# Moving the sum-of-squares accumulation of the later blocks from the vector engine to GpSimd

A Trainium2 kernel in raw Bass, reviewed for correctness before it was run.

## The reference

~~~python
import math
import jax
import jax.numpy as jnp
from jax import lax
import numpy as np
D_MODEL = 1024
BATCH = 1
SEQ = 2048
DEPTH = 1
DEC_BATCH = 8
DEC_SEQ = 4
PAST_LEN = 16384
PAGE_SIZE = 128
D_MIX = D_MODEL
CONV_CH = D_MIX // 2
CONV_WIDTH = 31
CONV_GROUPS = 4
MLSTM_HEADS = 4
MLSTM_WIDTH = D_MIX - CONV_CH
MLSTM_HEAD_DIM = MLSTM_WIDTH // MLSTM_HEADS
MLSTM_CHUNK = 64
D_FF = ((8 * D_MODEL // 3 + 127) // 128) * 128
FFN_CONV_WIDTH = 3
PLE_DIM = 256
EPS = 1e-6
OFF_Q = 2 * CONV_CH
OFF_K = OFF_Q + MLSTM_WIDTH
OFF_V = OFF_K + MLSTM_WIDTH
OFF_O = OFF_V + MLSTM_WIDTH
OFF_I = OFF_O + MLSTM_WIDTH
OFF_F = OFF_I + MLSTM_HEADS
IN_COLS = OFF_F + MLSTM_HEADS
kernel_name = "hymba_conformer_mlstm_convffn_step"
def rmsnorm(x, g):
    xf = x.astype(jnp.float32)
    y = xf * lax.rsqrt(jnp.mean(xf * xf, axis=-1, keepdims=True) + EPS)
    return (y * g.astype(jnp.float32)).astype(x.dtype)
def group_layernorm(x, g, b, groups):
    shp = x.shape
    xf = x.astype(jnp.float32).reshape(*shp[:-1], groups, shp[-1] // groups)
    mu = jnp.mean(xf, axis=-1, keepdims=True)
    var = jnp.mean(jnp.square(xf - mu), axis=-1, keepdims=True)
    y = ((xf - mu) * lax.rsqrt(var + EPS)).reshape(shp)
    return (y * g.astype(jnp.float32) + b.astype(jnp.float32)).astype(x.dtype)
def causal_dwconv(u, buf, w, b):
    width = w.shape[0]
    u_ext = jnp.concatenate([buf.astype(u.dtype), u], axis=1)
    y = lax.conv_general_dilated(
        u_ext, w[:, None, :].astype(u.dtype), window_strides=(1,), padding="VALID",
        dimension_numbers=("NWC", "WIO", "NWC"), feature_group_count=u.shape[-1])
    new_buf = u_ext[:, u_ext.shape[1] - (width - 1):]
    return y + b.astype(u.dtype), new_buf
def mlstm_chunkwise(q, k, v, i_pre, f_pre, C0, n0, m0):
    B, S, H, DH = q.shape
    L = math.gcd(S, MLSTM_CHUNK)
    NC = S // L
    def to_chunks(a):
        return jnp.swapaxes(a.reshape(B, NC, L, *a.shape[2:]), 0, 1)
    log_f = jax.nn.log_sigmoid(f_pre)
    causal = jnp.tril(jnp.ones((L, L), dtype=bool))
    def step(carry, inp):
        C, n, m = carry
        qc, kc, vc, ic, lfc = inp
        bcum = jnp.swapaxes(jnp.cumsum(lfc, axis=1), 1, 2)
        ih = jnp.swapaxes(ic, 1, 2)
        d = bcum[:, :, :, None] - bcum[:, :, None, :] + ih[:, :, None, :]
        d = jnp.where(causal, d, -jnp.inf)
        inter = bcum + m[:, :, None]
        m_t = jnp.maximum(inter, jnp.max(d, axis=-1))
        w_intra = jnp.exp(d - m_t[..., None])
        w_inter = jnp.exp(inter - m_t)
        s = jnp.einsum("blhd,bshd->bhls", qc, kc) * w_intra
        num = (jnp.einsum("bhls,bshe->bhle", s, vc)
               + jnp.einsum("blhd,bhde->bhle", qc, C) * w_inter[..., None])
        den = jnp.sum(s, axis=-1) + jnp.einsum("blhd,bhd->bhl", qc, n) * w_inter
        h = num / jnp.maximum(jnp.abs(den), jnp.exp(-m_t))[..., None]
        b_last = bcum[:, :, -1]
        g = b_last[..., None] - bcum + ih
        m_new = jnp.maximum(b_last + m, jnp.max(g, axis=-1))
        decay = jnp.exp(b_last + m - m_new)
        ws = jnp.exp(g - m_new[..., None])
        C_new = decay[..., None, None] * C + jnp.einsum("bhs,bshd,bshe->bhde", ws, kc, vc)
        n_new = decay[..., None] * n + jnp.einsum("bhs,bshd->bhd", ws, kc)
        return (C_new, n_new, m_new), jnp.swapaxes(h, 1, 2)
    (C1, n1, m1), hs = lax.scan(
        step, (C0, n0, m0),
        (to_chunks(q), to_chunks(k), to_chunks(v), to_chunks(i_pre), to_chunks(log_f)))
    h = jnp.swapaxes(hs, 0, 1).reshape(B, S, H, DH)
    return h, C1, n1, m1
def trunk_layer(x, p, conv_buf, C0, n0, m0, ffn_buf,
                g_mix_pre, w_in, b_igate, b_fgate, w_conv_mix, b_conv_mix, g_conv_norm,
                b_conv_norm, g_mlstm_norm, w_out, g_mix_post, g_ffn_pre, w_up, w_conv_ffn,
                b_conv_ffn, w_down, g_ffn_post, g_ple, w_ple, w_ple_gate):
    B, S, _ = x.shape
    f32 = jnp.float32
    h = rmsnorm(x, g_mix_pre)
    z = h @ w_in
    a = z[..., :CONV_CH] * jax.nn.sigmoid(z[..., CONV_CH:OFF_Q])
    a, conv_buf_new = causal_dwconv(a, conv_buf, w_conv_mix, b_conv_mix)
    a = jax.nn.silu(group_layernorm(a, g_conv_norm, b_conv_norm, CONV_GROUPS))
    def heads(t):
        return t.reshape(B, S, MLSTM_HEADS, MLSTM_HEAD_DIM).astype(f32)
    q = heads(z[..., OFF_Q:OFF_K]) * (MLSTM_HEAD_DIM ** -0.5)
    k = heads(z[..., OFF_K:OFF_V])
    v = heads(z[..., OFF_V:OFF_O])
    i_pre = z[..., OFF_I:OFF_F].astype(f32) + b_igate.astype(f32)
    f_pre = z[..., OFF_F:IN_COLS].astype(f32) + b_fgate.astype(f32)
    hm, C1, n1, m1 = mlstm_chunkwise(q, k, v, i_pre, f_pre,
                                     C0.astype(f32), n0.astype(f32), m0.astype(f32))
    mu = jnp.mean(hm, axis=-1, keepdims=True)
    var = jnp.mean(jnp.square(hm - mu), axis=-1, keepdims=True)
    hm = ((hm - mu) * lax.rsqrt(var + EPS)).reshape(B, S, MLSTM_WIDTH) * g_mlstm_norm.astype(f32)
    hm = (hm * jax.nn.sigmoid(z[..., OFF_O:OFF_I].astype(f32))).astype(x.dtype)
    mix = jnp.concatenate([a, hm], axis=-1) @ w_out
    x = x + rmsnorm(mix, g_mix_post)
    up = rmsnorm(x, g_ffn_pre) @ w_up
    up, ffn_buf_new = causal_dwconv(up, ffn_buf, w_conv_ffn, b_conv_ffn)
    f = jax.nn.gelu(up[..., :D_FF], approximate=True) * up[..., D_FF:]
    x = x + rmsnorm(f @ w_down, g_ffn_post)
    x = x + (p @ w_ple) * jax.nn.sigmoid(rmsnorm(x, g_ple) @ w_ple_gate)
    return (x, conv_buf_new, C1.astype(C0.dtype), n1.astype(n0.dtype), m1.astype(m0.dtype),
            ffn_buf_new)
def setup_inputs(seed: int = 0) -> dict:
    key = jax.random.key(seed)
    ks = jax.random.split(key, 32)
    nrm = jax.random.normal
    f32 = jnp.float32
    def gain(kk, n):
        return 1.0 + 0.05 * nrm(kk, (DEPTH, n), f32)
    return {
        "x_prompt": nrm(ks[0], (BATCH, SEQ, D_MODEL), f32),
        "x_sample": nrm(ks[1], (DEC_BATCH, DEC_SEQ, D_MODEL), f32),
        "p_prompt": nrm(ks[2], (DEPTH, BATCH, SEQ, PLE_DIM), f32),
        "p_sample": nrm(ks[3], (DEPTH, DEC_BATCH, DEC_SEQ, PLE_DIM), f32),
        "state_conv_mix": 0.5 * nrm(ks[4], (DEPTH, DEC_BATCH, CONV_WIDTH - 1, CONV_CH), f32),
        "state_mlstm_C": 0.3 * nrm(ks[5], (DEPTH, DEC_BATCH, MLSTM_HEADS, MLSTM_HEAD_DIM, MLSTM_HEAD_DIM), f32),
        "state_mlstm_n": 0.5 * jnp.abs(nrm(ks[6], (DEPTH, DEC_BATCH, MLSTM_HEADS, MLSTM_HEAD_DIM), f32)),
        "state_mlstm_m": nrm(ks[7], (DEPTH, DEC_BATCH, MLSTM_HEADS), f32),
        "state_conv_ffn": nrm(ks[8], (DEPTH, DEC_BATCH, FFN_CONV_WIDTH - 1, 2 * D_FF), f32),
        "g_mix_pre": gain(ks[9], D_MODEL),
        "w_in": nrm(ks[10], (DEPTH, D_MODEL, IN_COLS), f32) * D_MODEL ** -0.5,
        "b_igate": 0.1 * nrm(ks[11], (DEPTH, MLSTM_HEADS), f32),
        "b_fgate": 3.0 + 0.5 * nrm(ks[12], (DEPTH, MLSTM_HEADS), f32),
        "w_conv_mix": nrm(ks[13], (DEPTH, CONV_WIDTH, CONV_CH), f32) * CONV_WIDTH ** -0.5,
        "b_conv_mix": 0.02 * nrm(ks[14], (DEPTH, CONV_CH), f32),
        "g_conv_norm": gain(ks[15], CONV_CH),
        "b_conv_norm": 0.02 * nrm(ks[16], (DEPTH, CONV_CH), f32),
        "g_mlstm_norm": gain(ks[17], MLSTM_WIDTH),
        "w_out": nrm(ks[18], (DEPTH, D_MIX, D_MODEL), f32) * D_MIX ** -0.5,
        "g_mix_post": gain(ks[19], D_MODEL),
        "g_ffn_pre": gain(ks[20], D_MODEL),
        "w_up": nrm(ks[21], (DEPTH, D_MODEL, 2 * D_FF), f32) * D_MODEL ** -0.5,
        "w_conv_ffn": nrm(ks[22], (DEPTH, FFN_CONV_WIDTH, 2 * D_FF), f32) * FFN_CONV_WIDTH ** -0.5,
        "b_conv_ffn": 0.02 * nrm(ks[23], (DEPTH, 2 * D_FF), f32),
        "w_down": nrm(ks[24], (DEPTH, D_FF, D_MODEL), f32) * D_FF ** -0.5,
        "g_ffn_post": gain(ks[25], D_MODEL),
        "g_ple": gain(ks[26], D_MODEL),
        "w_ple": nrm(ks[27], (DEPTH, PLE_DIM, D_MODEL), f32) * PLE_DIM ** -0.5,
        "w_ple_gate": nrm(ks[28], (DEPTH, D_MODEL, D_MODEL), f32) * D_MODEL ** -0.5,
    }
def reference(x_prompt, x_sample, p_prompt, p_sample, state_conv_mix, state_mlstm_C,
              state_mlstm_n, state_mlstm_m, state_conv_ffn,
              g_mix_pre, w_in, b_igate, b_fgate, w_conv_mix, b_conv_mix, g_conv_norm,
              b_conv_norm, g_mlstm_norm, w_out, g_mix_post, g_ffn_pre, w_up, w_conv_ffn,
              b_conv_ffn, w_down, g_ffn_post, g_ple, w_ple, w_ple_gate):
    bp = x_prompt.shape[0]
    st_dtype = state_mlstm_C.dtype
    zc = jnp.zeros((bp, CONV_WIDTH - 1, CONV_CH), x_prompt.dtype)
    zC = jnp.zeros((bp, MLSTM_HEADS, MLSTM_HEAD_DIM, MLSTM_HEAD_DIM), st_dtype)
    zn = jnp.zeros((bp, MLSTM_HEADS, MLSTM_HEAD_DIM), st_dtype)
    zm = jnp.zeros((bp, MLSTM_HEADS), st_dtype)
    zf = jnp.zeros((bp, FFN_CONV_WIDTH - 1, 2 * D_FF), x_prompt.dtype)
    xp, xs = x_prompt, x_sample
    pc, pC, pn, pm, pf = [], [], [], [], []
    sc, sC, sn, sm, sf = [], [], [], [], []
    for l in range(DEPTH):
        params = (g_mix_pre[l], w_in[l], b_igate[l], b_fgate[l], w_conv_mix[l], b_conv_mix[l],
                  g_conv_norm[l], b_conv_norm[l], g_mlstm_norm[l], w_out[l], g_mix_post[l],
                  g_ffn_pre[l], w_up[l], w_conv_ffn[l], b_conv_ffn[l], w_down[l], g_ffn_post[l],
                  g_ple[l], w_ple[l], w_ple_gate[l])
        xp, c1, C1, n1, m1, f1 = trunk_layer(xp, p_prompt[l], zc, zC, zn, zm, zf, *params)
        pc.append(c1); pC.append(C1); pn.append(n1); pm.append(m1); pf.append(f1)
        xs, c2, C2, n2, m2, f2 = trunk_layer(
            xs, p_sample[l], state_conv_mix[l], state_mlstm_C[l], state_mlstm_n[l],
            state_mlstm_m[l], state_conv_ffn[l], *params)
        sc.append(c2); sC.append(C2); sn.append(n2); sm.append(m2); sf.append(f2)
    conv_mix_prompt = jnp.stack(pc)
    mlstm_C_prompt = jnp.stack(pC)
    mlstm_n_prompt = jnp.stack(pn)
    mlstm_m_prompt = jnp.stack(pm)
    conv_ffn_prompt = jnp.stack(pf)
    conv_mix_sample = jnp.stack(sc)
    mlstm_C_sample = jnp.stack(sC)
    mlstm_n_sample = jnp.stack(sn)
    mlstm_m_sample = jnp.stack(sm)
    conv_ffn_sample = jnp.stack(sf)
    return (xp, xs, conv_mix_prompt, mlstm_C_prompt, mlstm_n_prompt, mlstm_m_prompt,
            conv_ffn_prompt, conv_mix_sample, mlstm_C_sample, mlstm_n_sample, mlstm_m_sample,
            conv_ffn_sample)
_drawn_inputs = setup_inputs
def setup_inputs(seed=0):
    import zlib
    import numpy as np
    out = dict(_drawn_inputs(seed))
    spreads = {}
    factors = {'b_conv_mix': 2.679, 'b_conv_norm': 4.698, 'b_conv_ffn': 3.649, 'g_ple': 23.189}
    for name, (base, spread) in spreads.items():
        noise = np.random.default_rng([zlib.crc32(name.encode()), seed]).standard_normal(out[name].shape)
        drawn = base * np.exp(spread * noise) if base else spread * noise
        out[name] = jnp.asarray(drawn.astype(out[name].dtype))
    for name, factor in factors.items():
        out[name] = (out[name] * factor).astype(out[name].dtype)
    return out
~~~

## The kernel before

This version passed the check below.

Parts that the change does not touch are left out, as marked.

~~~python
from contextlib import ExitStack
import numpy as np
import concourse.bass as bass
from concourse import mybir
ALU = mybir.AluOpType
ACT = mybir.ActivationFunctionType
F32 = mybir.dt.float32
F32R = mybir.dt.float32r
BF16 = mybir.dt.bfloat16
P = 128
D = 1024
KD = D // P
SEQ, DEC_B, DEC_S = 2048, 8, 4
SAMP = DEC_B * DEC_S
TOK = SEQ + SAMP
NBLK = 5
T = TOK // NBLK
TP = T - SAMP
NCH = 4
GATES = 36
LC = T // NCH
LL = TP // NCH
CW = 31
CT = 4
H = 4
DF = 2816
FT = DF // P
FH = FT // 2
PLE = 2
EPS = 1e-6
E1 = P + 1
GROUPS = 108
UNITS = 108
FRONT = 12
EARLY = 8
LATE = FRONT - EARLY
G_OUT, G_EARLY = 24, 32
RAW = 2
RING = 3
FIN = [("ple", i) for i in range(KD)] + [("gate", i) for i in range(KD)]
# ... lines 41 to 53 left out
AT = {last: Places(last) for last in (False, True)}
# ... lines 55 to 73 left out
USED_UP = {last: used_up(last) for last in (False, True)}
# ... lines 75 to 90 left out
UNIT_ENDS = {last: unit_ends(last) for last in (False, True)}
PARTS = len(UNIT_ENDS[False][1])
SPLITS = UNITS
W_EARLY, W_LATE, W_FIN = 86, 94, 98
SPLIT_UNITS = [u for u in range(FRONT + UNITS)
               if not G_EARLY <= u < G_EARLY + EARLY and not AT[False].u_next <= u < AT[False].u_fin]
SPLIT_NTH = {u: r for r, u in enumerate(SPLIT_UNITS)}
assert len(SPLIT_UNITS) == SPLITS
SPLIT_ON_VECTOR = [SPLIT_NTH[u + RING] for first in (AT[False].u_dna, AT[False].u_dnb) for u in range(first, first + FH)
# ... lines 100 to 116 left out
def stores_before(u):
    return sum(split_at(r) % RING == u % RING and split_at(r) < u for r in range(SPLITS))
def stores_until(row):
    u = row - W_EARLY
    return u % RING, sum(v % RING == u % RING for v in range(u + 1))
VEC = {}
# ... lines 123 to 128 left out
NVEC = _at
MIX = [("g", 12), ("g", 13), ("rows", 0), ("g", 14), ("A", 0), ("g", 15), ("B", 0), ("g", 16), ("C", 0),
# ... lines 131 to 133 left out
BATCHES = ((0, 1, 2, 3), (4, 5, 6), (7,))
# ... lines 135 to 141 left out
def hymba_layer(nc, t):
    ctx = ExitStack()
    with ctx:
        def sb(name, shape, dt=F32):
            return ctx.enter_context(nc.sbuf_tensor(name, shape, dt))
        def signal(name, per, ring=0, unit=1):
            return Signal(ctx.enter_context(nc.semaphore(name)), per, ring, unit)
        with nc.sbuf_tensor("f_split", [P, FH, 2, T], F32R) as f:
# ... lines 150 to 185 left out
        wv_dec_b = mix_room[:, 1680 + DEC_B * E1:1680 + (DEC_B + 2) * E1].rearrange("p (b e) -> p b e", e=E1)
        sq = temp_room[:, 0:4 * T].rearrange("p (r t) -> p r t", r=4)
        hf = temp_room[:, 4 * T:8 * T].rearrange("p (r t) -> p r t", r=4)
        h_tok = temp_room[:, 0:H * 5 * E1].rearrange("p (h c e) -> p h c e", h=H, e=E1)
# ... lines 190 to 196 left out
        ple_t = out
        sq_sum = mix_room[:, 5 * T:6 * T]
        sig_t = mix_room[:, 4 * T:6 * T].rearrange("p (r t) -> p r t", r=2)
        qkv_tiles = qkv[:, :, :, :].rearrange("p r n t -> p (r n) t")
# ... lines 201 to 226 left out
        proj = [ctx.enter_context(nc.psum_tensor(f"proj{i}", [P, 512], F32)) for i in range(2)]
        m0, m1, m2, m3, m4, m5 = (ctx.enter_context(nc.psum_tensor(f"m{i}", [P, 512], F32)) for i in range(6))
# ... lines 229 to 244 left out
        s_evac = signal("s_evac", GROUPS, ring=2)
        s_sq = signal("s_sq", 40)
        s_squse = signal("s_squse", 40, ring=4)
        s_total = signal("s_total", 5)
        s_std = signal("s_std", 5)
        s_rstd = signal("s_rstd", 5)
# ... lines 251 to 286 left out
        s_cnew = signal("s_cnew", 0)
        s_cout = signal("s_cout", 0, unit=16)
        s_fext = signal("s_fext", FT)
        s_fconv = signal("s_fconv", FT, ring=2)
# ... lines 291 to 304 left out
        w_kept = nc.dram_tensor("w_kept", [UNITS, P, 2 * KD * P], F32, kind="Internal").ap()
# ... lines 306 to 310 left out
        def _(sp):
# ... lines 312 to 333 left out
            def used(blk, last, u):
                back = UNITS if u < FRONT else 0
                ends, parts, _ = UNIT_ENDS[last and not back]
                if u + back in parts:
                    sp.wait_ge(s_part.sem, s_part.done(blk, parts[u] + 1))
                else:
                    sp.wait_ge(s_proj.sem, s_proj.done(blk, ends[u + back][0] - back + 1))
            def load_split(blk, last, u):
                used(blk, last, u - RING)
                sp.dma_start(w[:, u % RING, :, :].bitcast(F32).rearrange("p s e -> p (s e)"), w_kept[source_of(u, last)]).then_inc(
                    s_w[u % RING].sem, 16)
            for r in range(RAW):
                load_raw(r)
            for name, home in late_homes.items():
                sp.dma_start(home, t["consts"][name]).then_inc(s_late.sem, 16)
            for r in range(RAW, SPLITS):
                load_raw(r)
                keep(r - RAW)
                for u in range(split_at(r - RAW) + 1, split_at(r - RAW + 1)):
                    kept(u)
                    slot, stores = stores_until(source_of(u, False))
                    sp.wait_ge(s_kept[slot].sem, 16 * stores)
                    load_split(0, False, u)
            for r in range(SPLITS - RAW, SPLITS):
                keep(r)
            for u in range(FRONT + UNITS, FRONT + UNITS + RING):
                kept(u)
            with sp.Fori(1, NBLK - 1) as blk:
                for u in range(FRONT, FRONT + UNITS):
                    load_split(blk, False, u)
            for u in range(FRONT, UNITS):
                load_split(NBLK - 1, True, u)
            sp.wait_ge(s_fin.sem, s_fin.done(NBLK - 1, KD))
            ends = [(t["conv_mix_p"], a_ext[:, :, TP:TP + CW - 1]), (t["conv_mix_s"], a_dec[:, :, :, DEC_S:]),
                    (t["c_p"], c_carry[:, :, :]), (t["m_out"], m_row[:, 1:T + 1]),
                    (t["up_p"], up_tail[:, :, :, :]), (t["up_s"], up_dec[:, :, :, :, :])]
            for dst, src in ends:
                sp.dma_start(dst, src).then_inc(s_end.sem, 16)
            sp.wait_ge(s_end.sem, 16 * len(ends))
            sp.wait_ge(s_yout.sem, s_yout.done(NBLK - 1, 1))
            sp.wait_ge(s_cout.sem, 16 * H)
        @block.gpsimd
        def _(pool):
            def low_part(n, r):
                slot = split_at(r) % RING
                pool.wait_ge(s_hi.sem, n + 1)
                nc.gpsimd.tensor_tensor(w[:, slot, 1, :], w_raw[:, r % RAW, :], w[:, slot, 0, :].bitcast(F32),
                                        ALU.subtract).then_inc(s_w[slot].sem, 16)
            for r in range(SPLITS):
                if r not in SPLIT_ON_VECTOR:
                    low_part(r, r)
        @block.tensor
        def _(pe):
            mm = nc.tensor.matmul
            pe.sem_inc(s_squse.sem, s_squse.ring)
            pe.wait_ge(s_setup.sem, SETUP)
            def split_product(dst, w_hi, w_lo, a_hi, a_lo, first, last):
                mm(dst, w_hi, a_hi, start=first, stop=False)
                mm(dst, w_hi, a_lo, start=False, stop=False)
                return mm(dst, w_lo, a_hi, start=False, stop=last)
            def group(blk, last, g, act, ready=None, part=None, then=None):
                    blocks = blocks_of(g, last)
                    if part is None or part[0] == 0:
                        pe.wait_ge(s_evac.sem, s_evac.free(blk, g))
                    seen = None if part is None or part[0] == 0 else blocks[part[0] - 1][0]
                    for n in range(*(part or (0, len(blocks)))):
                        u, b = blocks[n]
                        if u != seen:
                            pe.wait_ge(s_w[u % RING].sem, s_w[u % RING].done(blk, u // RING + 1))
                            seen = u
                        if ready:
                            ready(n)
                        cols = slice(b * P, b * P + P)
                        ins = split_product(proj[g % 2][:, 0:T], w[:, u % RING, 0, cols], w[:, u % RING, 1, cols],
                                            act[:, n, 0, :], act[:, n, 1, :], n == 0, n == len(blocks) - 1)
                        if (g, n) in UNIT_ENDS[last][2]:
                            ins.then_inc(s_part.sem, 1)
                        if n == len(blocks) - 1:
                            ins.then_inc(s_proj.sem, 1)
                        elif not last and g == G_EARLY + EARLY - 1:
                            ins.then_inc(s_hread.sem, 1)
                        if then and n in then:
                            then[n]()
            def norm_total(blk, n, sums=m4):
                pe.wait_ge(s_squse.sem, s_squse.done(blk, 8 * n + 8))
                for c in range(NCH):
                    ins = mm(sums[0:LC, c:c + 1], sq_sum[:, c * LC:(c + 1) * LC], ones[:, 0:1], start=(c == 0),
                             stop=True, skip_group_check=True)
                ins.then_inc(s_total.sem, 1)
            def norm_spread(blk, n, bank=m3):
                    pe.wait_ge(s_rstd.sem, s_rstd.done(blk, n + 1))
                    for c in range(NCH):
                        ins = nc.tensor.transpose(bank[:, c * LC:(c + 1) * LC], rstd[0:LC, c:c + 1].to_broadcast((LC, P)),
                                                  ident[0:LC, 0:LC])
                    ins.then_inc(s_rb.sem, 1)
            def gates(then=None):
                    for k in range(KD):
                        ins = split_product(m0[0:GATES, 0:T], wg[:, 0, k, :], wg[:, 1, k, :], h[:, k, 0, :], h[:, k, 1, :],
                                            k == 0, k == KD - 1)
                        if k == KD - 1:
                            ins.then_inc(s_gates.sem, 1)
                        if then and k in then:
                            then[k]()
            def two_groups(blk, last, g, act, ready):
# ... lines 438 to 447 left out
            def program(blk, last):
                L = LL if last else LC
# ... lines 450 to 467 left out
                def mix_to_features(i):
# ... lines 469 to 471 left out
                    for n in range(NCH):
# ... lines 473 to 475 left out
                        else:
                            ins = nc.tensor.transpose(m5[:, n * L:(n + 1) * L], h_tok[0:L, i - 4, n, 0:P],
                                                      ident[0:L, 0:L])
                    if i >= CT and last:
                        ins = nc.tensor.transpose(m5[:, TP:T], h_tok[0:SAMP, i - 4, 4, 0:P], ident[0:SAMP, 0:SAMP])
                    ins.then_inc(s_t2.sem, 1)
# ... lines 482 to 537 left out
                for what, i in MIX:
                    if what == "g":
                        turn = {17: conv_to_tokens, 20: mix_to_features}.get(i)
                        group(blk, last, i, h, then=turn and {2 * c: (lambda c=c: turn(c)) for c in range(CT)})
                    elif what == "half":
                        group(blk, last, G_OUT + i, f, wait_mix if i == 0 else None, (0, CT))
                    elif what == "more":
                        group(blk, last, G_OUT + i, f, wait_mix if i == 0 else None, (CT, KD - 1))
                    elif what == "rows":
                        row_columns()
                    elif what == "T2" and i > 0:
                        for k in BATCHES[i]:
                            mix_to_features(k)
# ... lines 551 to 558 left out
                at = AT[last]
                n_next, n_mix, n_ffn, n_post, n_ple = (None, 1, 2, 3, 4) if last else (1, 2, 3, 4, 5)
                m_next, m_ffn, m_again, m_ple = (None, 1, None, 2) if last else (1, 2, 3, 4)
                def spread_of(n):
# ... lines 563 to 565 left out
                for i in range(KD):
                    then = None
                    if not last and i == 2:
                        then = {5: lambda: norm_total(blk, n_next, sums=m5)}
                    elif not last and i == 3:
                        then = {2: lambda: norm_spread(blk, n_next, bank=m2)}
                    group(blk, last, G_OUT + i, f, wait_mix if i == 0 else None, (KD - 1, KD) if i < 2 else None, then)
                if last:
# ... lines 574 to 601 left out
                for n, (kind, i) in enumerate(FIN):
                    if kind == "ple":
                        group(blk, last, at.g_fin + n, f[:, KD:KD + PLE])
                        if i == 0 and not last:
                            norm_spread(blk, n_ple)
                        elif i == KD - 1 and last:
                            norm_total(blk, n_ple)
                            norm_spread(blk, n_ple)
                    elif i == 0:
                        two_groups(blk, last, at.g_fin + n, f, wait_h(m_ple))
                    elif i > 1:
                        group(blk, last, at.g_fin + n, f)
            for blk in range(NBLK):
                program(blk, blk == NBLK - 1)
        @block.scalar
        def _(act):
# ... lines 618 to 638 left out
            def square(blk, n, i, src):
                act.wait_ge(s_squse.sem, s_squse.free(blk, 8 * n + i))
                fn(sq[:, i % 4, :], src, ACT.Square).then_inc(s_sq.sem, 1)
            def root(blk, n, sums=m4, total=None):
                act.wait_ge(s_total.sem, s_total.done(blk, total))
                fn(std[0:LC, :], sums[0:LC, 0:NCH], ACT.Sqrt, bias=eps[0:LC, :], scale=1.0 / D).then_inc(s_std.sem, 1)
            def high_h(blk, nth, m, i, dst, src):
# ... lines 646 to 692 left out
            def program(blk, last, split=False):
                L = LL if last else LC
                at = AT[last]
                n_next, n_mix, n_ffn, n_post, n_ple = (None, 1, 2, 3, 4) if last else (1, 2, 3, 4, 5)
                hf_next, hf_ffn, hf_ple = (None, 1, 2) if last else (1, 2, 3)
                m_next, m_ffn, m_again, m_ple = (None, 1, None, 2) if last else (1, 2, 3, 4)
# ... lines 699 to 720 left out
                def batch_root(batch):
                    n = len(BATCHES[batch]) * (NCH + (1 if batch and last else 0))
                    act.wait_ge(s_lnvar.sem, s_lnvar.done(blk, batch + 1))
                    fn(ln_std[0:LC, 0:n], ln_mv[0:LC, 0:n, 1], ACT.Sqrt, bias=eps[0:LC, :]).then_inc(s_lnstd.sem, 1)
# ... lines 725 to 734 left out
                def head_a(i):
                    act.wait_ge(s_a.sem, s_a.done(blk, i + 1))
                    if last:
                        if i:
                            act.wait_ge(s_cout.sem, 16 * i)
                        act.dma_start(c_dec, t["c_dec"][i]).then_inc(s_cin.sem, 16)
                        fn(wexp[0:SAMP, TP:T], m0[0:SAMP, TP:T], ACT.Exp, bias=wcol[0:SAMP, 4, i:i + 1])
# ... lines 742 to 751 left out
                def head_c(i):
# ... lines 753 to 756 left out
                    ins.then_inc(s_inter.sem, 1)
                    if i == H - 1 and not last:
                        act.dma_start(x_next_b, t["x"][blk + 1, :, 4:8]).then_inc(s_xnb.sem, 16)
                        act.wait_ge(s_xna.sem, s_xna.done(blk, 2))
                        for k in range(4):
                            square(blk, n_next, k, x_next(k))
                    if last:
                        act.wait_ge(s_dec.sem, i + 1)
                        fn(inter[0:SAMP, 4, :], m1[0:SAMP, E1:2 * E1], ACT.Copy,
                           scale=winter[0:SAMP, 4, i:i + 1]).then_inc(s_decint.sem, 1)
                        act.wait_ge(s_cnew.sem, i + 1)
                        act.dma_start(t["c_s"][i], c_dec).then_inc(s_cout.sem, 16)
                for what, i in MIX:
                    if what == "g":
# ... lines 771 to 778 left out
                    elif what == "T1":
                        conv_tokens()
                    elif what == "T2" and i == 0:
                        conv_features()
                    elif what == "T2":
# ... lines 784 to 791 left out
                if not last:
                    act.wait_ge(s_xnb.sem, s_xnb.done(blk, 2))
                    for k in range(4, KD):
                        square(blk, n_next, k, x_next(k))
                for i in range(KD):
                    src = projected(blk, G_OUT + i)
# ... lines 798 to 801 left out
                    if not last:
                        if i == 1:
                            root(blk, n_next, m5, 2)
                        elif i in (2, 3):
                            for k in range(4 * i - 8, 4 * i - 4):
# ... lines 807 to 822 left out
                act.dma_start(p_raw, t["p"][blk]).then_inc(s_p.sem, 16)
                root(blk, n_mix, total=2 if last else 3)
                front(0)
                ffn_squares([0])
# ... lines 827 to 831 left out
                ffn_squares(range(6, KD))
                root(blk, n_ffn, total=3 if last else 4)
                front(4)
                front(5)
# ... lines 836 to 839 left out
                def up_pair(j, g):
# ... lines 841 to 847 left out
                    for n in range(2):
# ... lines 849 to 855 left out
                        split_next(blk, split, g + n)
                        if n == 0 and j % FH:
                            gelu(j - 1)
                def gelu(j):
# ... lines 860 to 865 left out
                for half, (up, down) in enumerate(((at.g_upa, at.g_dna), (at.g_upb, at.g_dnb))):
# ... lines 867 to 877 left out
                    for i in range(KD):
# ... lines 879 to 886 left out
                        split_next(blk, split, down + i)
                        if not last and i in (1, 2):
                            for k in range(4 * i - 4, 4 * i):
                                high_h(blk, None, m_again, k, h, x_next(k))
# ... lines 891 to 903 left out
                def finish(n):
# ... lines 905 to 913 left out
                    split_next(blk, split, at.g_fin + n)
                root(blk, n_post, total=4 if last else 5)
                front(EARLY)
                act.wait_ge(s_p.sem, s_p.done(blk, 1))
                fn(f[:, KD:KD + PLE, 0, :], p_raw, ACT.Copy).then_inc(s_phi.sem, 1)
                if last:
                    for i in range(KD):
                        ple_squares([i])
                        finish(i)
                    root(blk, n_ple, total=5)
                    ple_high(range(KD))
                else:
# ... lines 926 to 931 left out
                    ple_squares([7])
                    root(blk, n_ple, total=6)
                    for i in range(KD):
                        finish(i)
# ... lines 936 to 942 left out
                                  x[:, 4 * half:4 * half + 4, :]).then_inc(s_yout.sem, 16)
            program(0, False, split=True)
            for blk in range(1, NBLK - 1):
                program(blk, False)
            program(NBLK - 1, True)
        @block.vector
        def _(dve):
            v = nc.vector
            dve.sem_inc(s_gluuse.sem, s_gluuse.ring)
            dve.sem_inc(s_fconv.sem, s_fconv.ring)
            for dst, value in ((a_ext[:, :, T:], 0.0), (m_row[:, :], 0.0), (c_carry[:, :, :], 0.0),
                               (up_tail[:, :, :, :], 0.0), (stack[:, :], 0.0), (ones[:, :], 1.0), (eps, EPS),
                               (ln_mv, 0.0), (small[0:H, 72:84], 0.0)):
                v.memset(dst, value).then_inc(s_setup.sem, 1)
            dve.wait_ge(s_const.sem, 16 * n_const)
            dve.wait_ge(s_setup.sem, SETUP)
            def late_setup():
                dve.wait_ge(s_late.sem, 16 * n_late)
                v.tensor_copy(ident_b[:, :], ident[:, :]).then_inc(s_ready.sem, 1)
                v.tensor_copy(mask_b[:, :, :], out_room[:, 0:2 * T].rearrange("p (n t) -> p n t", n=2)).then_inc(s_ready.sem, 1)
                dve.wait_ge(s_gate_hi.sem, 1)
                v.tensor_tensor(wg[:, 1, :, :], w_gates[:, :, 0:GATES], wg[:, 0, :, :].bitcast(F32),
                                ALU.subtract).then_inc(s_ready.sem, 1)
            def program(blk, last, next_last=False, first=False, opening=False):
                L = LL if last else LC
                step = [0]
                at = AT[last]
                n_next, n_mix, n_ffn, n_post, n_ple = (None, 1, 2, 3, 4) if last else (1, 2, 3, 4, 5)
                hf_next, hf_ffn, hf_ple = (None, 1, 2) if last else (1, 2, 3)
                m_next, m_ffn, m_again, m_ple = (None, 1, None, 2) if last else (1, 2, 3, 4)
                before = 0 if first else STEPS_FIRST + (0 if opening else STEPS_OPENING) + (step3[0] - STEPS_DVE if last else 0)
                def mark(ins):
                    ins.then_inc(s_step.sem, 1)
                    step[0] += 1
                    return step[0]
                def after(n):
                    dve.wait_ge(s_step.sem, s_step.done(blk, before + n))
                def link(ins):
                    after(mark(ins))
                def col(name, i):
                    return vecs[:, VEC[name] + i:VEC[name] + i + 1]
                def inverse_root(n):
                    dve.wait_ge(s_std.sem, s_std.done(blk, n + 1))
                    v.reciprocal(rstd[0:LC, :], std[0:LC, :]).then_inc(s_rstd.sem, 1)
                def sum_squares(n, tiles):
                    for i in tiles:
                        if i == 0:
                            continue
                        dve.wait_ge(s_sq.sem, s_sq.done(blk, 8 * n + i + 1))
                        if i > 1:
                            dve.wait_ge(s_squse.sem, s_squse.done(blk, 8 * n + i))
                        v.tensor_tensor(sq_sum, sq[:, 0, :] if i == 1 else sq_sum, sq[:, i % 4, :],
                                        ALU.add).then_inc(s_squse.sem, 2 if i == 1 else 1)
                def low_h(m, i, dst, src):
                    dve.wait_ge(s_hhi.sem, s_hhi.done(blk, 8 * m + i + 1))
                    v.tensor_tensor(dst[:, i, 1, :], src, dst[:, i, 0, :].bitcast(F32),
                                    ALU.subtract).then_inc(s_h.sem, 1)
                def scaled(m, gain, i):
                    if i >= 4:
                        dve.wait_ge(s_h.sem, s_h.done(blk, 8 * m + i - 3))
                    v.scalar_tensor_tensor(hf[:, i % 4, :], x[:, i, :], col(gain, i), m3[:, 0:T], ALU.mult,
                                           ALU.mult).then_inc(s_hf.sem, 1)
                def normalise_first(n, m, gain, count):
                    dve.wait_ge(s_rb.sem, s_rb.done(blk, n + 1))
                    for i in range(count):
                        scaled(m, gain, i)
                def normalise_rest(m, gain, dst, count):
                    for i in range(KD):
                        low_h(m, i, dst, hf[:, i % 4, :])
                        if i + count < KD:
                            scaled(m, gain, i + count)
                def normalise_next(m, tiles):
                    for i in tiles:
                        v.scalar_tensor_tensor(x_next(i), x_next(i), col("g_mix_pre", i), m2[:, 0:T], ALU.mult,
                                               ALU.mult).then_inc(s_hf.sem, 1)
                    low_next(m, tiles)
                def low_next(m, tiles):
                    for i in tiles:
                        low_h(m, i, h, x_next(i))
                def add_residual(n, gain, n_after):
                    dve.wait_ge(s_rb.sem, s_rb.done(blk, n + 1))
                    marks = []
                    for i in range(KD + 1):
                        if i < KD:
                            marks.append(mark(v.scalar_tensor_tensor(out[:, i, :], out[:, i, :], col(gain, i),
                                                                     m3[:, 0:T], ALU.mult, ALU.mult)))
                        if i:
                            after(marks[i - 1])
                            v.tensor_tensor(x[:, i - 1, :], x[:, i - 1, :], out[:, i - 1, :],
                                            ALU.add).then_inc(s_xres.sem, 1)
                        if i >= 3:
                            sum_squares(n_after, [i - 3])
                    sum_squares(n_after, range(KD - 2, KD))
                def glu(c, lst, nth):
                    if c == 0:
# ... lines 1038 to 1048 left out
                def conv(pair, lst, nth, marks, taps):
                    n = TP if lst else T
                    for k in taps:
                        for c in (2 * pair, 2 * pair + 1):
# ... lines 1053 to 1055 left out
                            else:
                                after(marks[-1 if k == CW - 1 and c % 2 else -2])
                            if lst:
                                dec = acc[:, TP:T].rearrange("p (b r) -> p b r", r=DEC_S)
                                if k == 0:
                                    v.tensor_scalar(dec, a_dec[:, c, :, k:k + DEC_S], wt, col("b_conv_mix", c),
                                                    ALU.mult, ALU.add)
                                else:
                                    v.scalar_tensor_tensor(dec, a_dec[:, c, :, k:k + DEC_S], wt, dec, ALU.mult, ALU.add)
                            if k == 0:
                                ins = v.tensor_scalar(acc[:, 0:n], a_ext[:, c, k:k + n], wt, col("b_conv_mix", c),
                                                      ALU.mult, ALU.add)
                            else:
                                ins = v.scalar_tensor_tensor(acc[:, 0:n], a_ext[:, c, k:k + n], wt, acc[:, 0:n],
                                                             ALU.mult, ALU.add)
                            if k == CW - 1:
                                ins.then_inc(s_conv.sem, 1)
                            else:
                                marks.append(mark(ins))
                def make_rows(lst, nth):
                    L = LL if lst else LC
# ... lines 1077 to 1079 left out
                    if lst:
                        first = slice(TP, T, DEC_S)
                        n2 = mark(v.tensor_copy(row_t, row_f))
                        n3 = mark(v.tensor_copy(row_u, row_i))
                        n4 = mark(v.tensor_tensor(t_dec, row_f[:, first], m_dec0, ALU.add))
                        after(n4)
                        v.tensor_tensor(row_u[:, first], t_dec, row_i[:, first], ALU.max)
                        link(v.memset(row_t[:, first], -1e30))
                        scan_f, scan_i = row_t, row_u
                    else:
                        scan_f, scan_i = row_f, row_i
                    link(v.tensor_tensor_scan(m_row[:, 1:T + 1], scan_f, scan_i, m_row[:, 0:1], ALU.add, ALU.max))
                    link(v.tensor_tensor_scan(row_b, reset[:, int(lst), :], row_f, 0.0, ALU.mult, ALU.add))
                    n5 = mark(v.tensor_tensor(row_u, row_b, m_row[:, 1:T + 1], ALU.subtract))
                    v.tensor_tensor(stack[0:H, :], row_i, row_b, ALU.subtract)
                    v.tensor_scalar(stack[64:64 + H, :], m_row[:, 1:T + 1], -1.0, None, ALU.mult)
                    after(n5)
                    if lst:
                        v.tensor_tensor(stack[32:32 + H, TP:T].rearrange("p (b r) -> p b r", r=DEC_S),
                                        row_u[:, TP:T].rearrange("p (b r) -> p b r", r=DEC_S),
                                        m_dec0.unsqueeze(2).to_broadcast((H, DEC_B, DEC_S)), ALU.add)
                    v.tensor_tensor(stack[32:32 + H, 0:NCH * L].rearrange("p (c l) -> p c l", l=L),
                                    row_u[:, 0:NCH * L].rearrange("p (c l) -> p c l", l=L),
                                    m_row[:, 0:(NCH - 1) * L + 1:L].unsqueeze(2).to_broadcast((H, NCH, L)),
                                    ALU.add).then_inc(s_row.sem, 1)
                if first:
                    sum_squares(0, range(KD))
                    inverse_root(0)
                    dve.wait_ge(s_rb.sem, s_rb.done(blk, 1))
# ... lines 1109 to 1124 left out
                def pieces_of(batch):
                    size, tiles = L if batch else LC, [i % 4 for i in BATCHES[batch]]
                    return ([(i, n, size) for i in tiles for n in range(NCH)]
                            + ([(i, 4, SAMP) for i in tiles] if batch and last else []))
                def piece(batch, i, n, size):
                    return h_tok[0:size, i, n, 0:P] if batch else conv_tok[0:size, i, n, :]
                def batch_stats(batch):
                    pieces = pieces_of(batch)
                    for k, (i, n, size) in enumerate(pieces):
                        if batch == 0 and n == 0:
                            dve.wait_ge(s_ctok.sem, s_ctok.done(blk, i + 1))
                        ins = v.bn_stats(ln_bn[0:size, k, :], piece(batch, i, n, size))
# ... lines 1137 to 1187 left out
                def head_b(i):
# ... lines 1189 to 1191 left out
                    for c in range(NCH):
                        kv = m2[:, c * E1:(c + 1) * E1] if c < 3 else m3[:, 0:E1]
                        dst = c_st[:, c + 1, :] if c < 3 else c_carry[:, i, :]
                        ins = v.scalar_tensor_tensor(dst, c_st[:, c, :], decay[:, c:c + 1], kv, ALU.mult, ALU.add)
                        if c < 3:
                            link(ins)
# ... lines 1198 to 1207 left out
                def head_c(i):
                    dve.wait_ge(s_inter.sem, s_inter.done(blk, i + 1))
                    v.tensor_tensor(h_tok[0:L, i, 0:3, :], m0[0:L, 0:3 * E1].rearrange("p (c e) -> p c e", e=E1),
                                    inter[0:L, 0:3, :], ALU.add)
                    v.tensor_tensor(h_tok[0:L, i, 3, :], m1[0:L, 0:E1], inter[0:L, 3, :], ALU.add).then_inc(s_cuse.sem, 1)
                    dve.wait_ge(s_cuse.sem, s_cuse.done(blk, i + 1))
                    divide(i, 0, NCH, L)
                    if last:
                        dve.wait_ge(s_decint.sem, i + 1)
                        link(v.tensor_tensor(h_tok[0:SAMP, i, 4, :], m1[0:SAMP, 0:E1], inter[0:SAMP, 4, :], ALU.add))
                        divide(i, 4, 1, SAMP)
                        link(v.tensor_tensor(c_dec, c_dec, decay[:, 4:12].unsqueeze(2).to_broadcast((P, DEC_B, E1)),
                                             ALU.mult))
                        for src, b0, nb in ((m0, 0, 3), (m2, 3, 3), (m3, 6, 2)):
                            ins = v.tensor_tensor(c_dec[:, b0:b0 + nb, :], c_dec[:, b0:b0 + nb, :],
                                                  src[:, 0:nb * E1].rearrange("p (b e) -> p b e", e=E1), ALU.add)
                        ins.then_inc(s_cnew.sem, 1)
                marks = [0, 0]
# ... lines 1226 to 1261 left out
                if last:
                    dve.wait_ge(s_cout.sem, 16 * H)
                if last:
                    sum_squares(n_mix, range(KD))
                else:
                    sum_squares(n_next, range(KD))
                    inverse_root(n_next)
                    dve.wait_ge(s_rb.sem, s_rb.done(blk, n_next + 1))
                    normalise_next(m_next, range(4))
                    sum_squares(n_mix, range(3))
                    normalise_next(m_next, range(4, KD))
                    sum_squares(n_mix, range(3, KD))
                inverse_root(n_mix)
                dve.wait_ge(s_x.sem, s_x.done(blk, 1))
# ... lines 1276 to 1287 left out
                def conv_ffn(j):
# ... lines 1289 to 1292 left out
                    for k in range(3):
                        for n in range(2):
                            wt = col("w_conv_ffn", (2 - k) * 2 * FT + n * FT + j)
                            src, dst = s[:, n, 2 - k:2 - k + wide], acc[:, n, 0:wide]
                            if k == 0:
                                ins = v.tensor_scalar(dst, src, wt, col("b_conv_ffn", n * FT + j), ALU.mult, ALU.add)
                            else:
                                after(marks[n])
                                ins = v.scalar_tensor_tensor(dst, src, wt, dst, ALU.mult, ALU.add)
                            if k == 2 and n == 1:
                                ins.then_inc(s_fext.sem, 1)
                            else:
# ... lines 1305 to 1358 left out
                for i in range(KD):
                    dve.wait_ge(s_evac.sem, s_evac.done(blk, at.g_dnb + i + 1))
                    low_parts(at.g_dnb + i)
                    v.tensor_tensor(out[:, i, :], out[:, i, :], hf[:, i % 4, :], ALU.add).then_inc(s_dnadd.sem, 1)
                    if not last and i in (2, 3):
                        low_next(m_again, range(4 * i - 8, 4 * i - 4))
                    elif i < 2:
                        conv_next(1, range(21 + 5 * i, 26 + 5 * i))
                    if i >= 4:
                        sum_squares(n_post, range(4) if i == 4 else [i - 1])
                sum_squares(n_post, [KD - 1])
                inverse_root(n_post)
                def low_p():
# ... lines 1372 to 1384 left out
                for n, (kind, i) in enumerate(FIN):
# ... lines 1386 to 1388 left out
                    link(v.tensor_tensor(sig_t[:, i % 2, :], sig_t[:, i % 2, :], ple_t[:, i, :], ALU.mult))
                    v.tensor_tensor(x[:, i, :], x[:, i, :], sig_t[:, i % 2, :], ALU.add).then_inc(s_fin.sem, 1)
                if next_last:
                    step3[0] = step[0]
# ... lines 1393 to 1401 left out
SETUP = 9
STEPS_FIRST = 96
STEPS_OPENING = 30
STEPS_DVE = 310
STEPS_ACT = 3
def kernel(**inputs):
# ... lines 1408 to 1482 left out
    for name, arr in arrays.items():
        arr = np.ascontiguousarray(arr)
        sent[f"in_{name}"] = arr
        ap = nc.dram_tensor(f"in_{name}", arr.shape, mybir.dt.from_np(arr.dtype), kind="ExternalInput").ap()
# ... lines 1487 to 1490 left out
    for name, shape in outs.items():
        t[name] = nc.dram_tensor(f"out_{name}", shape, F32, kind="ExternalOutput").ap()
# ... lines 1493 to 1508 left out
~~~

## The change

The RMS norms need the sum over eight feature tiles of squares that the scalar engine writes to `sq`. In block 0 GpSimd is busy with the low parts of the weight split, but afterwards it is idle. From block 1 on it therefore takes over these sums for every norm except the one of the next block's input, using the same `s_sq` and `s_squse` handshakes plus a wait on `s_total` before it reuses `sq_sum`. The vector engine, freed of 28 adds per block, keeps block 0 and `n_next`.

~~~diff
--- before.py
+++ after.py
@@ -381,8 +381,22 @@
                                         ALU.subtract).then_inc(s_w[slot].sem, 16)
             for r in range(SPLITS):
                 if r not in SPLIT_ON_VECTOR:
                     low_part(r, r)
+            def sum_squares(blk, n, total):
+                pool.wait_ge(s_total.sem, s_total.done(blk, total - 1))
+                if (blk, n) == (NBLK - 1, 1):
+                    pool.wait_ge(s_cout.sem, 16 * H)
+                for i in range(1, KD):
+                    pool.wait_ge(s_sq.sem, s_sq.done(blk, 8 * n + i + 1))
+                    if i > 1:
+                        pool.wait_ge(s_squse.sem, s_squse.done(blk, 8 * n + i))
+                    nc.gpsimd.tensor_tensor(sq_sum, sq[:, 0, :] if i == 1 else sq_sum, sq[:, i % 4, :],
+                                            ALU.add).then_inc(s_squse.sem, 2 if i == 1 else 1)
+            for blk in range(1, NBLK):
+                last = blk == NBLK - 1
+                for n in range(1, 5) if last else range(2, 6):
+                    sum_squares(blk, n, n + 1)
         @block.tensor
         def _(pe):
             mm = nc.tensor.matmul
             pe.sem_inc(s_squse.sem, s_squse.ring)
@@ -984,8 +998,10 @@
                 def inverse_root(n):
                     dve.wait_ge(s_std.sem, s_std.done(blk, n + 1))
                     v.reciprocal(rstd[0:LC, :], std[0:LC, :]).then_inc(s_rstd.sem, 1)
                 def sum_squares(n, tiles):
+                    if blk and n != n_next:
+                        return
                     for i in tiles:
                         if i == 0:
                             continue
                         dve.wait_ge(s_sq.sem, s_sq.done(blk, 8 * n + i + 1))
~~~

## The check

The check is the build for the chip, then a run in the instruction-level simulator with its race detector on. The run must end, and the outputs must be finite and agree with the reference within bounds. The ways it can end:

A. it passes
B. a data race: two accesses to the same memory (SBUF, PSUM or DRAM) that nothing orders, a PSUM bank conflict among them
C. a semaphore race: a wait that different increments can meet, or an increment or clear that is not ordered with a wait and can change what the wait sees
D. deadlock or hang: instructions wait on each other for ever, whether the build finds the cycle, the simulator stops, or the run times out
E. NaN or inf turns up in an output or on the way
F. wrong values: finite, but they differ from the reference by more than the check allows
G. a read of memory that was never written or still holds another tile's data, or an access out of bounds
H. the build refuses the kernel: no space, an operand or instruction that the hardware rules do not allow, or a check of the builder such as low-precision accumulation
I. the chip stops the program with an error

## The review, before the run

**Coverage.** Vector now returns on `if blk and n != n_next`. GpSimd runs n = 2..5 in blocks 1 to 3 and n = 1..4 in block 4, where `n_next` is None. Those are exactly n_mix, n_ffn, n_post and n_ple, so no norm is summed twice or dropped. Block 0 stays on vector, `first` included.

**`s_squse` counts.** Each norm gives 2 + 6 = 8 increments, as before. Block 0 gives 48; block 1 starts at 40 + 8·1 = 48.

**Two engines on one semaphore.**
- Vector's `n_next` increments precede GpSimd's n_mix increments, because GpSimd waits for `s_total.done(blk, 2)`, which PE raises after reading the complete `n_next` sum.
- GpSimd's n_ple increments precede vector's next `n_next`: PE's `norm_total`, then `root`, then `s_std`, then `inverse_root`.
- All increments form one chain, so no wait can be met by a stray one.

**`s_total` index.** `root` uses totals 2..6 for n = 1..5, and 2..5 in the last block, so total = n+1 throughout. The wait on total-1 is the previous norm. In block 4 with n = 1 it is 5·4 + 1 = 21, the n_ple of block 3.

**`sq_sum` (mix_room 2080..2496).**
- Its previous reader is PE, covered by `s_total`. The RAW chain inside a norm waits on `s_squse.done(blk, 8 * n + i)`.
- It overlaps `sig_t[:, 1]`, which is written in FIN only after `root(n_ple)`.
- In ordinary blocks vector's `n_next` sum already comes after the mixing phase.
- In block 4 GpSimd writes first, so it needs all mixing users finished. `s_cout >= 16 * H` covers the decode state work, and `s_sq` of n_mix needs PE's output groups, which need every mix feature.

**`sq` (temp_room 0..1664).** It overlaps `h_tok`. Vector reuses it only after an `inverse_root(n)`, which follows GpSimd's last read through PE and the scalar engine. The scalar engine's slot reuse still waits on `s_squse.free`.

**Orderings vector used to supply.** This is the place that deserves the least trust.
- `std`: `root(n+1)` must follow vector's reciprocal of n. n_ffn and n_ple squares need `s_xres` and n_post squares need `s_dnadd`, all later vector work. For n_mix in ordinary blocks, before `root(n_mix)` the scalar engine runs `high_h` on `x_next`, which needs `s_hf`, produced after `inverse_root(n_next)`.
- `m4`: the squares of a norm follow the previous `root` in the scalar engine's order, so PE's next write comes after that read. `n_next` uses `m5`.
- `m3` and `m2`: `norm_spread` waits for `s_rstd`, still raised by vector after its earlier reads.
- `h`: n_mix's `s_squse` used to imply that all `low_next` of `m_next` was done. The early groups need their own `s_h` wait; that line is among those left out, though `wait_h` exists for it.
- `out` and `x`: vector overwrites them only after the `s_std` that follows the squares reading them.

**Deadlock.** GpSimd's split work ends within block 0, since of the `program` calls only `program(0, False, split=True)` splits. Afterwards its norms come in the same order as PE's and the scalar engine's. In the last block `ple_squares([i])` precedes `finish(i)` and waits only on GpSimd and `s_xres`.

**Vector steps.** `sum_squares` never calls `mark`, so `STEPS_DVE` and `before` hold.

**Hardware rules.** Both operands are fp32 in SBUF. The Trainium skill's PSUM page bars GpSimd from PSUM, and none is touched. Its GPSIMD page warns that consecutive Pool instructions do not synchronise the cores; these work on their own partitions and wait between adds anyway.

**Numerics.** Same operands and order, so the same sums.

Chances: A 86%, B 7%, C 2%, D 2%, E 0.5%, F 1%, G 0.5%, H 1%, I 0%.

Forecast: A

## The result

The version passed the check. It also gave the right result on a Trainium2 chip.

## An earlier try

An earlier version of this change failed with a data race:

~~~text
RaceCondition: Single-core race (core 0)
WRITE(mix_room) without proper synchronization with prior op WRITE(mix_room) which is Pool instruction #109, but this WRITE is only synchronized with Pool instructions through #108.
Prior Instruction I-1412 :  PL TensorTensor out=[dt.float32@mix_room_set+2080:[[2970, 128], [1, 416]]] in=[dt.float32@temp_room_set:[[3328, 128], [1, 416]], dt.float32@temp_room_set+416:[[3328, 128], [1, 416]]] op=AluOpType.add  update:S[s_squse]+=2
Current Instruction I-23983 : DVE TensorTensor out=[dt.float32@mix_room_set+2080:[[2970, 128], [1, 416]]] in=[dt.float32@temp_room_set:[[3328, 128], [1, 416]], dt.float32@temp_room_set+416:[[3328, 128], [1, 416]]] op=AluOpType.add  update:S[s_squse]+=2
~~~

From that version to this one:

~~~diff
--- before.py
+++ after.py
@@ -378,18 +378,20 @@
                 slot = split_at(r) % RING
                 pool.wait_ge(s_hi.sem, n + 1)
                 nc.gpsimd.tensor_tensor(w[:, slot, 1, :], w_raw[:, r % RAW, :], w[:, slot, 0, :].bitcast(F32),
                                         ALU.subtract).then_inc(s_w[slot].sem, 16)
             for r in range(SPLITS):
                 if r not in SPLIT_ON_VECTOR:
                     low_part(r, r)
             def sum_squares(blk, n, total):
                 pool.wait_ge(s_total.sem, s_total.done(blk, total - 1))
+                if (blk, n) == (NBLK - 1, 1):
+                    pool.wait_ge(s_cout.sem, 16 * H)
                 for i in range(1, KD):
                     pool.wait_ge(s_sq.sem, s_sq.done(blk, 8 * n + i + 1))
                     if i > 1:
                         pool.wait_ge(s_squse.sem, s_squse.done(blk, 8 * n + i))
                     nc.gpsimd.tensor_tensor(sq_sum, sq[:, 0, :] if i == 1 else sq_sum, sq[:, i % 4, :],
                                             ALU.add).then_inc(s_squse.sem, 2 if i == 1 else 1)
             for blk in range(1, NBLK):
                 last = blk == NBLK - 1
                 for n in range(1, 5) if last else range(2, 6):
@@ -991,19 +993,19 @@
                     dve.wait_ge(s_step.sem, s_step.done(blk, before + n))
                 def link(ins):
                     after(mark(ins))
                 def col(name, i):
                     return vecs[:, VEC[name] + i:VEC[name] + i + 1]
                 def inverse_root(n):
                     dve.wait_ge(s_std.sem, s_std.done(blk, n + 1))
                     v.reciprocal(rstd[0:LC, :], std[0:LC, :]).then_inc(s_rstd.sem, 1)
                 def sum_squares(n, tiles):
-                    if not (first or opening) and n != n_next:
+                    if blk and n != n_next:
                         return
                     for i in tiles:
                         if i == 0:
                             continue
                         dve.wait_ge(s_sq.sem, s_sq.done(blk, 8 * n + i + 1))
                         if i > 1:
                             dve.wait_ge(s_squse.sem, s_squse.done(blk, 8 * n + i))
                         v.tensor_tensor(sq_sum, sq[:, 0, :] if i == 1 else sq_sum, sq[:, i % 4, :],
                                         ALU.add).then_inc(s_squse.sem, 2 if i == 1 else 1)
~~~

## Which parts matter

Each of these was run through the same check:

- the change without its part at lines 385 to 385 (from `@block.tensor`) of the kernel before: deadlocked ("DeadlockException: Deadlock detected! / simulate(): machine quiescent with 8 timeline(s) still parked — deadlock: /   core 0 I-18539: parked on SemWait { wait: SyncWait { sync_type: semaphore, id: 123, ant_name: Some("s_squse"), wait_mode: sem_ge_imm, wait_value: Some(61), wait_reg: None }, receive_overhead_ns: 8 }")
- the change without its part at lines 988 to 988 (from `for i in tiles:`) of the kernel before: failed with a data race ("RaceCondition: Single-core race (core 0) / WRITE(mix_room) without proper synchronization with prior op WRITE(mix_room) which is Pool instruction #96, but this WRITE is only synchronized with Pool instructions through #94. / Prior Instruction I-1373 :  PL TensorTensor wait:S[s_squse]>=62 out=[dt.float32@mix_room_set+2080:[[2970, 128], [1, 416]]] in=[dt.float32@mix_room_set+2080:[[2970, 128], [1, 416]], dt.float32@temp_room_set+832:[[3328, 128], [1, 416]]] op=AluOpType.add  update:S[s_squse]++1")

## Why

**One summing engine per norm.** Vector skips with `if blk and n != n_next`. GpSimd runs `for blk in range(1, NBLK)` over `range(2, 6)`, or `range(1, 5)` in the last block. The two sets are complements: block 0 and `n_next` belong to vector, and n_mix, n_ffn, n_post and n_ple of blocks 1 to 4 belong to GpSimd. Both runs with a part left out show at n_mix of block 1 that both halves are needed.

- Without the vector guard the run stopped with a race on `mix_room+2080`, which is `sq_sum` (5·416 = 2080). The prior write, Pool #96, waited for `s_squse>=62`. With the 4 that PE adds at the start, 62 = 4 + 40·1 + 8·2 + 2, so this is block 1, n_mix, `i` = 2.
- Without the GpSimd part, the wait for 61 fits the scalar engine's `square` of block 1, n_mix, `i` = 4 (40 + 20 + 1). In the code order of that step the squares 0 to 3 come first and need at most 60. The add of `i` = 1 would then raise the count from 60 to 62, and square 4 needs that. No engine was left to make that add, because vector returned early. The message names no engine, and `Signal` is left out, so this rests on the values.

**The earlier try.** Its guard was `not (first or opening)`, while GpSimd chose by block number. Its race was between Pool #109 and a vector write, both the `i == 1` form with `update:S[s_squse]+=2`. With #96 as `i` = 2 of n_mix and seven adds per norm, #102 opens n_ffn and #109 opens n_post of block 1. The instruction numbers agree: 1412 − 1373 = 39, three for each of 13 adds. So a vector add to `sq_sum` met GpSimd's n_post sum with nothing between them. The calls that set `first` and `opening` are left out, so which vector trip this was, and why it showed at n_post and not at n_mix, is not settled. The new guard tests the same quantity as GpSimd's loop.

**Reuse of `sq_sum` between norms.** PE reads it in `norm_total`, then raises `s_total`. GpSimd starts with `pool.wait_ge(s_total.sem, s_total.done(blk, total - 1))`. For block 1, n = 2 this is 5 + 2 = 7: six norms of block 0 plus `n_next` of block 1. Without this wait, only what the `s_sq` waits imply would stand between PE's read and the next write; with `total` in place of `total - 1` GpSimd would wait for the total of its own unfinished sum. Both are not run.

**The decode state in the last block.** `act.dma_start(t["c_s"][i], c_dec)` reads SBUF and `s_cout` reports its end. Vector used to wait for `16 * H` before its own n_mix sum, and that wait stayed with vector while the sum moved. GpSimd now has its own `pool.wait_ge(s_cout.sem, 16 * H)`. The neighbour `wv_dec_b` begins at 1680 + 8·129, which suggests that `c_dec` fills 1680 to 2712 and covers `sq_sum`; its line is left out. The earlier try lacked this wait, but its race named a Pool add of block 1, and no run leaves out this wait alone, so its need is not run.

**Chain inside a norm.** Each add after the first waits for `s_squse.done(blk, 8 * n + i)`. The increments stay 2 + 6 by GpSimd and, as before, one by one up to 8, so PE's `done(blk, 8 * n + 8)` is unchanged.

**Orders vector used to supply.** `std`, `m3`, `h` and `out` were once also ordered by vector doing the sums. The race detector found no missing order in the passing run; it does not name which wait carries each.

## On a chip

A simulator pass leaves open how the moved adds behave in time: the Trainium skill's SBUF page says that a vector instruction with two SBUF inputs contends with a GpSimd instruction that reads SBUF, and that the later one blocks. That concerns speed, and no timing is shown. The result on a Trainium2 chip was right, which is one reported outcome and no proof for every engine timing.

## The review in hindsight

The review forecast A and was right. The step that decided it is the coverage paragraph: "Those are exactly n_mix, n_ffn, n_post and n_ple, so no norm is summed twice or dropped." That is the property both runs with a part left out break, and most likely the one the earlier try lost. The `s_total` count of 21 for the last block is also right: six totals in block 0 and five in each of blocks 1 to 3.

Two points are loose. The `s_squse` count gives "block 1 starts at 40 + 8·1 = 48" and leaves out the 4 that `pe.sem_inc(s_squse.sem, s_squse.ring)` adds. The tool's 62 shows the offset; the argument is not changed, since the waits made with `done` include the same 4.

The review says `s_cout >= 16 * H` "covers the decode state work". The sharper reason, if `c_dec` covers `sq_sum`, is the last head's DMA read of `c_dec`, which may still be in flight: the scalar engine's order only issues it, and in the printed lines no `s_sq` or `s_total` count shows its end. Vector's old wait in the same place, printed in the kernel before, pointed to this.

The place named as least trusted, the orders that vector used to supply, was a sound choice. Its `h` item was left open on a line that is not printed.

## What to carry to other kernels

When work moves from one engine to another, derive the condition that drops it and the loop that adds it from the same quantity, and list both sets; a norm summed by both engines raced here, and one summed by neither deadlocked. Look also for waits that stood in front of the moved work on the old engine, such as one for a DMA that still reads the room, and carry them over. The old engine's program order no longer puts such a wait before the moved work, and of a DMA's semaphore count only the full value, not an intermediate one, means that all its data landed, as the DMA page of the Trainium skill states.
